# A change to a kernel

A Trainium2 kernel in raw Bass. Each change is traced through the code before it is run; then its result is given, and at the end why.

## The inputs

From the reference program:

~~~python
D_MODEL = 1024
BATCH = 1
SEQ = 256
DEPTH = 2
N_MEM = 256
EPS = 1e-6
DA_HEADS = 8
DA_HEAD_DIM = 64
DA_V_DIM = 2 * DA_HEAD_DIM
DA_WIDTH = DA_HEADS * DA_V_DIM
DA_QK_COLS = DA_HEADS * 2 * DA_HEAD_DIM
DA_LAMBDA_STD = 0.1
Q_BLOCK = 128
SSM_EXPAND = 2
SSM_INNER = SSM_EXPAND * D_MODEL
SSM_HEAD_DIM = 64
SSM_HEADS = SSM_INNER // SSM_HEAD_DIM
SSM_GROUPS = 4
SSM_STATE = 128
SSM_CONV = 5
SSM_CHUNK = 128
SSM_BC_COLS = SSM_GROUPS * SSM_STATE
SSM_CONV_CH = SSM_INNER + 2 * SSM_BC_COLS
SSM_DT_COLS = 2 * SSM_HEADS
DT_MIN = 0.001
DT_MAX = 0.1
XA_HEADS = 4
XA_HEAD_DIM = D_MODEL // XA_HEADS
XA_WIDTH = XA_HEADS * XA_HEAD_DIM
N_BRANCH = 3
GATE_COLS = N_BRANCH * D_MODEL
IN_SIZES = (DA_QK_COLS, DA_QK_COLS, DA_WIDTH, SSM_INNER, SSM_CONV_CH, SSM_DT_COLS, XA_WIDTH, GATE_COLS)
IN_COLS = sum(IN_SIZES)
BRANCH_IN = DA_WIDTH + SSM_INNER + XA_WIDTH
FFN_HIDDEN = -(-8 * D_MODEL // (3 * 256)) * 256
kernel_name = "hybrid_diffattn_bimamba2_memxattn_encoder"
~~~

The reference program's inputs, by name, type and shape:

~~~text
x: float32 [1, 256, 1024]
mem: float32 [1, 256, 1024]
mix_norm_g: float32 [2, 1024]
w_in: float32 [2, 1024, 12352]
da_lambda_q1: float32 [2, 64]
da_lambda_k1: float32 [2, 64]
da_lambda_q2: float32 [2, 64]
da_lambda_k2: float32 [2, 64]
da_subln_g: float32 [2, 128]
ssm_conv_w: float32 [2, 5, 3072]
ssm_conv_b: float32 [2, 3072]
ssm_dt_bias: float32 [2, 2, 32]
ssm_A_log: float32 [2, 2, 32]
ssm_D: float32 [2, 32]
ssm_norm_g: float32 [2, 2048]
mem_norm_g: float32 [2, 1024]
w_mem_kv: float32 [2, 1024, 2048]
w_branch: float32 [2, 4096, 1024]
w_out: float32 [2, 1024, 1024]
ffn_norm_g: float32 [2, 1024]
w_ffn_in: float32 [2, 1024, 5632]
w_ffn_out: float32 [2, 2816, 1024]
final_norm_g: float32 [1024]
~~~

## The kernel

This version passes the check below. Parts that the changes do not touch are left out, as marked.

~~~python
import math
from contextlib import ExitStack
import concourse.bass as bass
from concourse import mybir
F32 = mybir.dt.float32
F32R = mybir.dt.float32r
BF16 = mybir.dt.bfloat16
U32 = mybir.dt.uint32
ACT = mybir.ActivationFunctionType
ALU = mybir.AluOpType
AX = mybir.AxisListType
P = 128
D = 1024
T = 256
NT = T // P
KT = D // P
DEPTH = 2
EPS = 1e-6
HEADS, HALF = 8, 4
# ... lines 20 to 22 left out
HPG = SH // SG
# ... lines 24 to 34 left out
RING = 4
LOOKAHEAD = 3
UT = 2
UC = 512
# ... lines 39 to 55 left out
GROUPS = layer_groups()
FIRST_UNIT = [sum(x[2] for x in GROUPS[:i]) for i in range(len(GROUPS))]
UNITS = sum(x[2] for x in GROUPS)
# ... lines 59 to 69 left out
def layer_plan():
    plan = {engine: {} for engine in ("sp", "pe", "act", "dve", "pool")}
    def put(u, engine, kind, i=0):
        plan[engine].setdefault(u, []).append((kind, i))
    def first(kind, b):
# ... lines 75 to 83 stand in the diff
    put(5, "dve", "norm_scale")
    for b in range(4):
# ... lines 86 to 191 left out
    put(u + 2, "dve", "ffn_diag")
    put(u + 3, "pe", "ffn_row")
# ... lines 194 to 211 stand in the diff
          side_uses):
    ctx = ExitStack()
    with ctx:
        def sb(name, cols, dtype=F32):
            return ctx.enter_context(nc.sbuf_tensor(name, [P, cols], dtype))
        def sem(name):
            return ctx.enter_context(nc.semaphore(name))
        xN_t = sb("xN", NT * D)
        hH_t, hL_t = sb("hH", KT * T, F32R), sb("hL", KT * T, F32R)
        with nc.sbuf_tensor("actHf", [P, 32 * T], F32) as actHf:
# ... lines 222 to 227 left out
        wH_t, wL_t = sb("wH", RING * UT * UC, F32R), sb("wL", RING * UT * UC, F32R)
        regA, regB, scr = sb("regA", 6144), sb("regB", 6144), sb("scr", 6400)
# ... lines 230 to 234 left out
        ident = sb("ident", P)
# ... lines 236 to 240 left out
        def v3(ap, n):
            return ap.rearrange("p (a b) -> p a b", a=n)
        xN = v3(xN_t[:, :], NT)
# ... lines 244 to 246 left out
        wH = wH_t[:, :].rearrange("p (s k c) -> p s k c", s=RING, k=UT)
        wL = wL_t[:, :].rearrange("p (s k c) -> p s k c", s=RING, k=UT)
        DA_A, SSM_A, XA_A, MEM_A, MRG_A = 0, 8, 24, 24, 0
        mkT, mvN, xqT = v3(actHf[:, T * (SSM_A + 8):T * (SSM_A + 16)], KT), v3(regA[:, 2048:4096], NT), v3(regA[:, 4096:6144], KT)
        BT, CT = v3(regA[:, 0:1024], SG), v3(regA[:, 1024:2048], SG)
        xsN = [v3(actHf[:, T * (SSM_A + 4 * g):T * (SSM_A + 4 * g + 4)], NT) for g in range(SG)]
        memN, mtmp = v3(regA[:, 0:2048], NT), regA[:, 2048:4096]
        prm, hN = v3(regB[:, 2048:2432], 3), v3(regB[:, 4096:6144], NT)
        qT = [v3(regB[:, 3072 * i:3072 * i + 1024], HALF) for i in range(2)]
        kT = [v3(regB[:, 3072 * i + 1024:3072 * i + 2048], HALF) for i in range(2)]
# ... lines 257 to 262 stand in the diff
        yN = [v3(actLf[:, T * (SSM_A + 12):T * (SSM_A + 16)], HALF * NT), v3(actLf[:, T * (SSM_A + 8):T * (SSM_A + 12)], HALF * NT)]
        cin = v3(scr[:, 3584:4624], 4)
# ... lines 265 to 278 left out
        gB = scr[:, 1024:2048]
# ... lines 280 to 283 left out
        ones = onesR[:, :].bitcast(F32)
# ... lines 285 to 288 left out
        eps = small[:, 0:1]
        lam4, nlam2, sub2 = small[:, 2:6], small[:, 6:8], small[:, 8:10]
        ms, mr = small[:, 10:12], small[:, 12:14]
# ... lines 292 to 297 left out
        s4, r4 = small[:, 72:76], small[:, 76:80]
        xsum, xr, xss = small[:, 80:82], small[:, 82:84], small[:, 84:88]
        p_mem = small[:, 88:96]
        PS = [ctx.enter_context(nc.psum_tensor(f"PS{i}", [P, 1024], F32)) for i in range(2)]
        S = [ctx.enter_context(nc.psum_tensor(f"S{i}", [P, 512], F32)) for i in range(4)]
        par_in, row_in, x_in, stored = (sem(n) for n in ("par_in", "row_in", "x_in", "stored"))
        mem_in = [sem(f"mem_in{t}") for t in range(NT)]
        raw_in = [sem(f"raw_in{s}") for s in range(RING)]
        h_done = [sem(f"h_done{s}") for s in range(RING)]
        l_done = [sem(f"l_done{s}") for s in range(RING)]
        unit_used = [sem(f"unit_used{s}") for s in range(RING)]
        psum_free = [sem(f"psum_free{i}") for i in range(2)]
# ... lines 310 to 317 stand in the diff
            "sq", "sum", "std", "scaled", "turned", "h", "ready"))
        f_turned, f_high, f_ready, f_sq, f_sum, f_std, f_diag, f_row = (sem("ffn_" + n) for n in (
            "turned", "h", "ready", "sq", "sum", "std", "diag", "row"))
        sp_pace, pe_pace = sem("sp_pace"), sem("pe_pace")
        xa_sc, xa_max, xa_exp, xa_p, xa_turned, xa_copied, xa_pv, xa_h, xa_y = (sem("xa_" + n) for n in (
            "sc", "max", "exp", "p", "turned", "copied", "pv", "h", "y"))
        da_sc, da_max, da_exp, da_att, da_turned, da_copied, da_pv, da_sd, da_n, da_yt, da_h, da_y = (
            sem("da_" + n) for n in ("sc", "max", "exp", "att", "turned", "copied", "pv", "sd", "n",
# ... lines 326 to 333 left out
        rowb_in = [sem(f"rowb_in{b}") for b in range(len(RB))]
        cst_turned, cst_copied, cst_stored, log_done = (sem(n) for n in (
            "cst_turned", "cst_copied", "cst_stored", "dt_log"))
        base_ready, fwd_done = sem("dt_base"), sem("ssm_fwd")
        slope_ready = sem("slope_ready")
        prod_done, cbdiag_done, dgain_done = sem("cb_prod"), sem("cb_diag"), sem("d_gain")
        xw_done, off_done, xsd_done, y_done, sd_done, n_done, yt_done, gh_done, ssm_y = (
            sem("ssm_" + n) for n in ("xw", "off", "xsd", "y", "sd", "n", "yt", "gh", "out"))
        sg_used, br_done = sem("sg_used"), sem("br_done")
# ... lines 343 to 349 stand in the diff
        w_out_v = w_out.rearrange("l (k p) c -> l p k c", p=P)
        w_fi_v = w_ffn_in.rearrange("l (k p) (s c) -> l p k s c", p=P, s=2)
        w_fo_v = w_ffn_out.rearrange("l (k p) c -> l p k c", p=P)
        def cols(view, lay, k, col, n=UC):
            return view[lay, :, k:k + UT, col:col + n]
        def unit_source(lay, g, c):
            kind, b, _, _ = GROUPS[g]
            k = UT * c
            if kind == "mk":
                return cols(w_kv_v, lay, k, UC * b)
            if kind == "mv":
                return cols(w_kv_v, lay, k, D + UC * b)
            if kind == "down":
                return cols(w_fo_v, lay, k, UC * b)
            if kind in ("out", "outb"):
                return cols(w_out_v, lay, k + (4 if kind == "outb" else 0), UC * b)
            if kind.startswith("br"):
                first = {"br0": 0, "br1": 8, "br2": 24}[kind]
                return cols(w_br_v, lay, first + k, UC * b)
            col = {"xq": XQ0, "q": DA_Q, "k": DA_K, "v": DA_V, "xbc": XBC0, "z": Z0, "gate0": GATE0,
                   "gate1": GATE0 + D, "gate2": GATE0 + 2 * D}[kind]
# ... lines 371 to 376 stand in the diff
            u = FIRST_UNIT[g] + GROUPS[g][2] - 1
            eng.wait_ge(unit_used[u % RING], use(lay, u) + extra + 2)
        def wait_evacuated(eng, lay, kind, b):
            g = GI[kind, b]
            eng.wait_ge(psum_free[g % 2], used_after(lay, g))
# ... lines 382 to 404 left out
        def _(sp):
            def load_mem():
# ... lines 407 to 422 stand in the diff
                c = u % UNITS - FIRST_UNIT[g]
                kind, b = GROUPS[g][:2]
                sp.wait_ge(l_done[slot], n + 1)
                sp.sem_inc(sp_pace, 1)
                if kind == "ffn":
                    b = col if col is not None else b
                    dst = raw[:, slot].rearrange("p k (s c) -> p k s c", s=2)
                    for k in range(UT):
                        sp.dma_start(dst[:, k], w_fi_v[lay, :, UT * c + k, :, bass.ds(b * T, T)]
                                     ).then_inc(raw_in[slot], 16)
                elif kind == "dt":
# ... lines 434 to 440 stand in the diff
            for i, v in enumerate((lq1, lk1, lq2, lk2)):
                sp.dma_start(scr[:, 2048 + P * i:2048 + P * (i + 1)],
                             v.rearrange("l d -> (l d)").partition_broadcast(P)).then_inc(row_in, 16)
            rows3 = v3(rows[:, :], DEPTH)
# ... lines 445 to 458 stand in the diff
                    elif kind == "rows":
                        g, c, hf = tick(i)
                        if i == 0:
                            sp.wait_ge(cst_stored, 16 * lay + 16)
                            sp.wait_ge(xa_pv, XH * lay + XH)
                        elif i >= len(RF):
                            sp.wait_ge(diff_done, 16 * lay + i - len(RF) + 1)
                        if i == 1:
                            sp.sem_inc(sp_pace, 1)
# ... lines 468 to 470 left out
                        sp.sem_inc(sp_pace, 1)
# ... lines 472 to 475 left out
                        sp.dma_start(RB[i % len(RB)], cs_rows[c, q, :].partition_broadcast(P)
                                     ).then_inc(rowb_in[i % len(RB)], 16)
                each_step("sp", lambda u, g, c: load(lay, u + LOOKAHEAD), lambda g: None, lambda *s: step(lay, *s),
                          ffn_loads)
# ... lines 480 to 487 stand in the diff
            side = [0, 0, 0, 0]
            def take(lay, bank):
                pe.wait_ge(side_free[bank], lay * side_uses[bank] + side[bank] + 1)
                side[bank] += 1
            def mm(o, l, r, first, last):
                return nc.tensor.matmul(o, l, r, start=first, stop=last, skip_group_check=True)
            def turn(dst, src):
                for k in range(2):
                    for t in range(NT):
                        at = T * k + P * t
                        ins = nc.tensor.transpose(dst[:, at:at + P], src(t, k), ident[:, :])
# ... lines 499 to 505 stand in the diff
            for i in range(3):
                n = 114 if i == 2 else P
                ins = nc.tensor.transpose(PS[1][:, P * i:P * i + n], prm[0:n, i, :], ident[0:n, 0:n])
# ... lines 509 to 543 left out
            def unit(lay, u, g, c, extra_u=0, extra_g=0):
# ... lines 545 to 551 left out
                aH_, aL_, a0 = operand(kind)
                first_unit, last_unit = c == 0 and kind != "outb", c == units - 1 and kind != "out"
                if layout == "T":
                    for m in range(4):
                        for kk in range(UT):
# ... lines 557 to 561 left out
                            mm(o, w_h, aL_[:, k, :], False, False)
                    pe.wait_ge(l_done[slot], use(lay, u) + extra_u + 2)
                    for m in range(4):
                        for kk in range(UT):
# ... lines 566 to 571 stand in the diff
                            k = a0 + UT * c + kk
                            a_h, a_l = aH_[:, k, P * t:P * (t + 1)], aL_[:, k, P * t:P * (t + 1)]
                            o = dst[:, UC * t:UC * (t + 1)]
# ... lines 575 to 577 left out
                    pe.wait_ge(l_done[slot], use(lay, u) + extra_u + 2)
                    for t in range(NT):
                        for kk in range(UT):
                            a_h = aH_[:, a0 + UT * c + kk, P * t:P * (t + 1)]
# ... lines 582 to 595 left out
            def step(lay, kind, i):
# ... lines 597 to 605 left out
                elif kind == "ffn_turn":
                    pe.wait_ge(x_half, 4 * lay + 3 + i)
                    for b in range(2 * i, 2 * i + 2):
                        take(lay, b)
                        turn(S[b], lambda t, k: xN[:, t, P * (2 * b + k):P * (2 * b + k + 1)]).then_inc(f_turned, 1)
                elif kind == "ffn_row":
                    take(lay, 0)
                    pe.wait_ge(f_diag, lay + 1)
                    for t in range(NT):
# ... lines 615 to 621 stand in the diff
                        wait_evacuated(pe, lay, "mk", 1)
                    take(lay, i % 2)
# ... lines 624 to 765 left out
            for lay in range(DEPTH):
                side[:] = setup_side
# ... lines 768 to 781 stand in the diff
                act.wait_ge(unit_used[slot], n + 1)
                if GROUPS[UNIT_GROUP[u % UNITS]][0] == "dt":
                    q = slice(0, 256)
                else:
                    q = slice(0, UT * UC)
                nc.scalar.copy(wH[:, slot].rearrange("p k c -> p (k c)")[:, q],
                               raw[:, slot].rearrange("p k c -> p (k c)")[:, q]).then_inc(h_done[slot], 1)
            def evac(lay, g, extra=0):
# ... lines 790 to 804 stand in the diff
                    if n > 0:
                        act.wait_ge(conv_done, 6 * lay + n)
                    nc.scalar.copy(cin[:, :, 2:2 + T], v3(src[:, :], 4))
                    for j in range(4):
                        t = 4 * b + j
                        q = CONV_T * 2 + t
                        ins = nc.scalar.activation(conv_tile(n)[:, j, :], src[:, T * j:T * (j + 1)], ACT.Identity,
                                                   bias=p_cb[:, t:t + 1], scale=p_cw[:, q:q + 1])
                    ins.then_inc(psum_free[pair], 1)
                elif kind == "z":
                    act.wait_ge(da_pv, HEADS * lay + HALF) if b < 2 else act.wait_ge(da_sc, HEADS * lay + HEADS)
                    wait_full(act, lay, g)
                    nc.scalar.activation(zN[:, :, UC * b:UC * (b + 1)], v3(src[:, :], NT),
                                         ACT.Silu).then_inc(psum_free[pair], 1)
                elif kind.startswith("gate"):
                    wait_full(act, lay, g)
                    before = sum(x[0].startswith("br") for x in GROUPS[:g])
                    if before and kind + str(b) != "gate11":
# ... lines 823 to 844 stand in the diff
                act.wait_ge(mem_turned, b + 1 if n is None else 4 * n + 4 + b + 1)
                for k in range(2):
                    ins = nc.scalar.activation(actH[:, MEM_A + 2 * b + k, :], S[b][:, T * k:T * (k + 1)], ACT.Copy,
                                               scale=gain[:, 2 * b + k:2 * b + k + 1])
                ins.then_inc(mem_h, 1)
            def square_half(h):
                for t in range(NT):
                    nc.scalar.activation(squares[2 * h + t], xN[:, t, UC * h:UC * (h + 1)], ACT.Square,
                                         accum_out=xss[:, 2 * h + t:2 * h + t + 1])
                return act.drain()
            def high_turned(b, gain):
                for k in range(2):
                    ins = nc.scalar.activation(hH[:, 2 * b + k, :], S[b][:, T * k:T * (k + 1)], ACT.Copy,
                                               scale=gain[:, 2 * b + k:2 * b + k + 1])
# ... lines 859 to 862 left out
            def step(lay, kind, i):
# ... lines 864 to 877 left out
                elif kind == "mrg_high":
                    for b in range(2 * i, 2 * i + 2):
                        act.wait_ge(mrg_turned, 4 * lay + b + 1)
                        nc.scalar.activation(actH[:, MRG_A + 2 * b:MRG_A + 2 * b + 2, :], v3(S[b][:, :], 2),
                                             ACT.Copy, scale=0.5).then_inc(mrg_h, 1)
                elif kind == "ffn_high":
# ... lines 884 to 886 left out
                    square_half(i).then_inc(f_sq, 1)
                elif kind == "ffn_root":
# ... lines 889 to 897 stand in the diff
                        slope_tile(1)
                    b = i % 2
                    act.wait_ge(xa_max, XH * lay + i + 1)
                    for t in range(NT):
                        ins = nc.scalar.activation(sc[b][:, T * t:T * (t + 1)], S[b][:, T * t:T * (t + 1)], ACT.Exp,
                                                   bias=nmx[b][:, t:t + 1], scale=1.0 / 16.0,
                                                   accum_out=sm[b][:, t:t + 1])
                    ins.then_inc(side_free[b], 1)
# ... lines 906 to 1004 left out
                elif kind == "square":
                    g, c = i // 2, i % 2
                    act.wait_ge(y_done, 8 * lay + i + 1)
                    nc.scalar.activation(junk[:, :], zN[:, c, UC * g:UC * (g + 1)], ACT.Square,
                                         accum_out=s4[:, i % 4:i % 4 + 1])
                elif kind == "ssm_root":
                    act.drain()
                    nc.scalar.activation(r4, s4, ACT.Sqrt, bias=eps, scale=1.0 / 512).then_inc(sd_done, 1)
                elif kind == "ssm_high":
                    g, c = i // 2, i % 2
                    act.wait_ge(yt_done, 8 * lay + i + 1)
                    for j in range(4):
                        q = 4 * g + j
                        ins = nc.scalar.activation(actH[:, SSM_A + q, P * c:P * (c + 1)],
# ... lines 1019 to 1038 stand in the diff
                    kind, b = GROUPS[g][:2]
                    if kind == "ffn":
                        hidden(lay, g, slice(2 * b * T, (2 * b + 2) * T))
                def ffn_loop(g):
                    u0 = FIRST_UNIT[g]
                    with act.Fori(0, FFN_LOOP) as i:
                        for c in range(8):
                            split_h(lay, u0 + c + LOOKAHEAD, 2 * i)
# ... lines 1047 to 1058 stand in the diff
            nc.gpsimd.memset(eps, EPS)
            pool.drain()
            nc.gpsimd.affine_select(out=ident[:, :], in_=ident[:, :], compare_op=ALU.not_equal, fill=1.0, base=0,
                                    pattern=[[-1, P]], channel_multiplier=1)
            pool.drain().then_inc(ident_ready, 1)
# ... lines 1064 to 1071 left out
            nc.gpsimd.iota(scr[:, 3072:3584], pattern=[[P, NT], [-1, T]], base=0, channel_multiplier=1,
                           allow_small_or_imprecise_dtypes=True)
# ... lines 1074 to 1080 stand in the diff
                pool.wait_ge(h_done[slot], n + 1)
                nc.gpsimd.tensor_tensor(wL[:, slot].rearrange("p k c -> p (k c)")[:, q],
                                        raw[:, slot].rearrange("p k c -> p (k c)")[:, q],
                                        wH[:, slot].rearrange("p k c -> p (k c)")[:, q].bitcast(F32),
                                        ALU.subtract).then_inc(l_done[slot], 1)
            def step(lay, kind, i):
# ... lines 1087 to 1099 left out
                elif kind == "skip":
# ... lines 1101 to 1107 left out
                    nc.gpsimd.tensor_tensor(v3(xsd[i % 2], HPG), v3(xsN[g][:, c, :], HPG),
                                            dgain[:, SH * c + HPG * g:SH * c + HPG * (g + 1)].unsqueeze(2)
                                            .broadcast_to([P, HPG, DH]),
# ... lines 1111 to 1117 stand in the diff
                        for c in range(8):
                            split_l(lay, u0 + c + LOOKAHEAD, 2 * i)
# ... lines 1120 to 1129 left out
        def _(dve):
            v = nc.vector
            for s in range(RING):
                dve.sem_inc(l_done[s], 1)
            for i in range(4):
                dve.sem_inc(side_free[i], 1)
# ... lines 1136 to 1142 stand in the diff
                dve.wait_ge(h_done[slot], n + 1)
                v.tensor_tensor(wL[:, slot].rearrange("p k c -> p (k c)")[:, q],
                                raw[:, slot].rearrange("p k c -> p (k c)")[:, q],
                                wH[:, slot].rearrange("p k c -> p (k c)")[:, q].bitcast(F32),
                                ALU.subtract).then_inc(l_done[slot], 1)
# ... lines 1148 to 1153 left out
            def params(lay):
# ... lines 1155 to 1159 left out
                v.tensor_copy(p_ssm, par[:, bass.ds(lay * 16 + 336, 16)])
                v.tensor_copy(p_sub, sub2[:, bass.ds(lay, 1)])
# ... lines 1162 to 1174 stand in the diff
                for k in range(2):
                    q = 2 * b + k
                    ins = low(actL[:, MEM_A + q, :], S[b][:, T * k:T * (k + 1)], actH[:, MEM_A + q, :], g[:, q:q + 1])
                ins.then_inc(side_free[b], 1)
                dve.drain().then_inc(mem_ready, 1)
            def evac(lay, g, extra=0):
                kind, b = GROUPS[g][:2]
                pair = g % 2
                src = PS[pair]
                cols = slice(UC * b, UC * (b + 1))
                if kind.startswith("br"):
# ... lines 1186 to 1194 left out
                    else:
                        v.scalar_tensor_tensor(v3(sig, NT), v3(sig, NT), 1.0, v3(src[:, :], NT), ALU.add, ALU.mult
                                               ).then_inc(psum_free[pair], 1)
                        if kind == "br2":
                            dve.drain().then_inc(br_done, 1)
                        else:
                            dve.drain()
                            v.tensor_tensor(mrg[:, :, cols], mrg[:, :, cols], v3(sig, NT), ALU.add)
                            dve.drain().then_inc(sg_used, 1)
# ... lines 1204 to 1209 stand in the diff
                                    ).then_inc(psum_free[pair], 1)
                    dve.drain().then_inc(x_half, 1)
            def hidden(lay, g, tile, extra=0):
                pair = g % 2
# ... lines 1214 to 1226 left out
            def sum_halves(done):
                v.tensor_tensor(xsum, xss[:, 0:2], xss[:, 2:4], ALU.add)
                dve.drain().then_inc(done, 1)
# ... lines 1230 to 1235 left out
            def step(lay, kind, i):
# ... lines 1237 to 1264 left out
                elif kind == "ffn_diag":
                    dve.wait_ge(f_std, lay + 1)
                    v.reciprocal(xr, xsum)
                    dve.drain()
# ... lines 1269 to 1278 stand in the diff
                    v.tensor_reduce(mx[b][:, 0:2], v3(S[b][:, :], 2), AX.X, ALU.max)
                    dve.drain()
                    v.tensor_scalar(nmx[b][:, 0:2], mx[b][:, 0:2], -1.0 / 16.0, None, ALU.mult).then_inc(xa_max, 1)
# ... lines 1282 to 1447 left out
                elif kind == "ssm_low":
# ... lines 1449 to 1451 left out
                    for j in range(4):
                        q = 4 * g + j
                        at = slice(P * c, P * (c + 1))
                        ins = low(actL[:, SSM_A + q, at], S[bank][:, P * j:P * (j + 1)], actH[:, SSM_A + q, at],
                                  p_ssm[:, q:q + 1])
                    ins.then_inc(side_free[bank], 1)
# ... lines 1458 to 1460 left out
                v.tensor_copy(t[:, :], scr[:, 2560 + P * i:2560 + P * (i + 1)])
            dve.drain().then_inc(ones_ready, 1)
# ... lines 1463 to 1477 stand in the diff
            dve.drain()
            v.tensor_reduce(lam4, scr[:, 4096:4352].rearrange("p (a c) -> p a c", a=4), AX.X, ALU.add)
# ... lines 1480 to 1486 left out
            for lay in range(DEPTH):
                v.tensor_scalar(nlam2[:, lay:lay + 1], nlam2[:, lay:lay + 1], -lambda_init(lay), None, ALU.add)
# ... lines 1489 to 1495 stand in the diff
                    kind, b = GROUPS[g][:2]
                    if kind == "ffn":
                        if b == 0:
                            dve.wait_ge(f_row, lay + 1)
                            v.tensor_copy(rstd, S[0][:, 0:T]).then_inc(side_free[0], 1)
# ... lines 1501 to 1504 left out
                def ffn_loop(g):
                    u0 = FIRST_UNIT[g]
                    with dve.Fori(0, FFN_LOOP) as i:
                        for c in range(8):
                            split_l(lay, u0 + c + LOOKAHEAD, 2 * i)
# ... lines 1510 to 1524 stand in the diff
def kernel(**inputs):
    import numpy as _np
# ... lines 1527 to 1539 left out
~~~

## The check

Each version is built for the chip and then run in the instruction-level simulator with its race detector on. The run must end, and the outputs must be finite and agree with the reference within bounds. A version can fail by a data race, a semaphore race, a deadlock, NaN or inf, wrong values, a read of memory that it has not written, or a refusal by the build. The simulator fills memory that was never written with NaN and refuses most reads of bytes that still belong to an earlier tile.

## Change 1, to the kernel above

~~~diff
--- before.py
+++ after.py
@@ -75,9 +75,13 @@
         return FIRST_UNIT[GI[kind, b]]
     late = {("q", 0): 1, ("z", 0): 2, ("k", 1): 1, ("z", 2): 1, ("v", 0): 2, ("xbc", 1): 1, ("z", 3): 2}
     for g, (kind, b, units, _) in enumerate(GROUPS):
-        if kind in ("mk", "mv", "xq", "q", "k", "v", "xbc", "z", "gate0", "gate1", "gate2"):
+        if kind == "mk":
+            put(FIRST_UNIT[g] + units, "dve", "mk", g)
+        if kind in ("mv", "xq", "q", "k", "v", "xbc", "z", "gate0", "gate1", "gate2"):
             put(FIRST_UNIT[g] + units + late.get((kind, b), 0), "act", "evac", g)
     put(1, "dve", "params")
+    put(2, "pe", "mem_row")
+    put(3, "dve", "mem_row")
     put(2, "act", "norm_square")
     put(3, "dve", "norm_sum")
     put(4, "act", "norm_root")
@@ -194,18 +198,19 @@
     u = first("down", 0)
     put(u, "sp", "mem_load")
     put(u + 6, "act", "mem_stats")
-    put(u + 7, "dve", "mem_scale")
+    put(u + 7, "dve", "mem_rstd")
     for b in range(4):
         put(u + 9 + 2 * b, "pe", "mem_turn", b)
         put(u + 10 + 2 * b, "act", "mem_high", b)
         put(u + 10 + 2 * b, "dve", "mem_low", b)
+    put(first("down", 1) + 9, "dve", "fin_bias")
     return plan
 PLAN = layer_plan()
 def pool_splits(u):
     u %= UNITS
     mixing = FIRST_UNIT[GI["xbc", 5]] <= u < FIRST_UNIT[GI["gate1", 1]]
     return u % 2 == 1 and u >= 2 * RING and not mixing
-SIDE_USES = [29, 25, 29, 22]
+SIDE_USES = [30, 25, 29, 22]
 PAR_LOADS, ROW_LOADS = 7, 7
 def build(nc, x, mem, mix_norm_g, w_in, lq1, lk1, lq2, lk2, subln_g, conv_w, conv_b, dt_bias, A_log, D_skip,
           ssm_norm_g, mem_norm_g, w_mem_kv, w_branch, w_out, ffn_norm_g, w_ffn_in, w_ffn_out, final_norm_g, out,
@@ -257,6 +262,8 @@
         vN = [v3(regB[:, 3072 * i + 2048:3072 * i + 3072], NT) for i in range(2)]
         zN, mrg = v3(regB[:, 0:4096], NT), v3(regB[:, 4096:6144], NT)
         rdiag, rstd = v3(regB[:, 2048:2304], NT), regB[:, 2304:2560]
+        mdiag, mrow = v3(regB[:, 2560:2816], NT), regB[:, 2816:3072]
+        fin = mrg
         squares = [regB[:, UC * i:UC * (i + 1)] for i in range(2 * NT)]
         sc = [scr[:, 1024 * i:1024 * (i + 1)] for i in range(2)]
         attT = v3(scr[:, 2048:2560], NT)
@@ -310,8 +317,8 @@
         side_free = [sem(f"side_free{i}") for i in range(4)]
         tri_ready, ident_ready, ones_ready = sem("tri_ready"), sem("ident_ready"), sem("ones_ready")
         par_turned, lam_sum, lam_exp = (sem(n) for n in ("par_turned", "lam_sum", "lam_exp"))
-        mem_scaled, mem_turned, mem_h, mem_ready, mem_std = (sem(n) for n in (
-            "mem_scaled", "mem_turned", "mem_h", "mem_ready", "mem_std"))
+        mem_diag, mem_bcast, mem_turned, mem_h, mem_ready, mem_std = (sem(n) for n in (
+            "mem_diag", "mem_bcast", "mem_turned", "mem_h", "mem_ready", "mem_std"))
         par_ready = sem("par_ready")
         x_half = sem("x_half")
         sq_done, sum_done, std_done, hn_done, h_turned, hh_done, h_ready = (sem("norm_" + n) for n in (
@@ -343,7 +350,9 @@
         mrg_sum, mrg_turned, mrg_h, mrg_ready = (sem("mrg_" + n) for n in ("sum", "turned", "h", "ready"))
         gate_scaled, gate_done, up_done, hid_h, hid_ready = (sem(n) for n in (
             "gate_scaled", "gate_done", "up_done", "hid_h", "hid_ready"))
-        fin_in, fin_sq, fin_sum, fin_std, fin_done = (sem("fin_" + n) for n in ("in", "sq", "sum", "std", "done"))
+        down_half = sem("down_half")
+        fin_in, fin_sq, fin_bias, fin_x, fin_std, fin_rstd, fin_done = (sem("fin_" + n) for n in (
+            "in", "sq", "bias", "x", "std", "rstd", "done"))
         w_in_v = w_in.rearrange("l (k p) c -> l p k c", p=P)
         w_kv_v = w_mem_kv.rearrange("l (k p) c -> l p k c", p=P)
         w_br_v = w_branch.rearrange("l (k p) c -> l p k c", p=P)
@@ -371,6 +380,8 @@
             return cols(w_in_v, lay, k, col + UC * b)
         def use(lay, u):
             return lay * (UNITS // RING) + u // RING
+        def past_end(lay, u):
+            return lay == DEPTH - 1 and u >= UNITS
         def used_after(lay, g):
             return lay * (NGROUPS // 2) + g // 2 + 2
         def wait_full(eng, lay, g, extra=0):
@@ -407,16 +418,9 @@
                 for t in range(NT):
                     sp.dma_start(memN[:, t, :], mem[0, P * t:P * (t + 1), :]).then_inc(mem_in[t], 16)
             load_mem()
-            sp.dma_start(prm[0:120, 0:DEPTH, :], conv_w.rearrange("l t (c q) -> (t c) l q", q=P)).then_inc(par_in, 16)
-            sp.dma_start(prm[120:128, 0:DEPTH, :], mem_norm_g.rearrange("l (c q) -> c l q", q=P)
-                         ).then_inc(par_in, 16)
-            at = 0
-            for v in (conv_b, mix_norm_g, ffn_norm_g, ssm_norm_g):
-                src = v.rearrange("l (c q) -> (l c) q", q=P)
-                sp.dma_start(prm[at:at + src.shape[0], 2, :], src).then_inc(par_in, 16)
-                at += src.shape[0]
-            sp.dma_start(prm[112:114, 2, :], subln_g).then_inc(par_in, 16)
             def load(lay, u, extra=0, col=None):
+                if past_end(lay, u):
+                    return
                 slot = u % RING
                 n = use(lay, u) + extra
                 g = UNIT_GROUP[u % UNITS]
@@ -434,7 +438,7 @@
                     dst = raw[:, slot].rearrange("p k c -> p (k c)")[:, 0:256].rearrange("p (k c) -> p k c", k=4)
                     sp.dma_start(dst, w_in_v[lay, :, 4 * c:4 * c + 4, DT0:DT0 + 64]).then_inc(raw_in[slot], 32)
                 else:
-                    src = unit_source(1 - lay if u >= UNITS else lay, g, c)
+                    src = unit_source(lay + u // UNITS, g, c)
                     sp.dma_start(raw[:, slot], src).then_inc(raw_in[slot], 32)
             for u in range(3):
                 load(0, u)
@@ -445,14 +449,14 @@
             for at, n, v in ((0, 64, dt_bias.rearrange("l a b -> l (a b)")),
                              (64, 64, A_log.rearrange("l a b -> l (a b)")), (128, SH, D_skip)):
                 sp.dma_start(rows3[:, :, at:at + n], v.partition_broadcast(P)).then_inc(row_in, 16)
-            with sp.Fori(0, DEPTH) as lay:
+            for lay in range(DEPTH):
                 def ffn_loads(g):
                     u0 = FIRST_UNIT[g]
                     with sp.Fori(0, FFN_LOOP) as i:
                         for c in range(8):
                             load(lay, u0 + c + LOOKAHEAD, 2 * i, FFN_FIRST + 2 * i + (c + LOOKAHEAD) // 4)
                 def step(lay, kind, i):
-                    if kind == "mem_load":
+                    if kind == "mem_load" and lay < DEPTH - 1:
                         sp.wait_ge(y_done, 8 * lay + 8)
                         sp.sem_inc(sp_pace, 1)
                         load_mem()
@@ -480,8 +484,8 @@
             sp.wait_ge(hid_ready, N_FFN * DEPTH)
             sp.dma_start(gB, final_norm_g.partition_broadcast(P)).then_inc(fin_in, 16)
             for t in range(NT):
-                sp.wait_ge(fin_done, t + 1)
-                sp.dma_start(out[0, P * t:P * (t + 1), :], xN[:, t, :]).then_inc(stored, 16)
+                sp.wait_ge(fin_done, 2 * t + 2)
+                sp.dma_start(out[0, P * t:P * (t + 1), :], fin[:, t, :]).then_inc(stored, 16)
             sp.wait_ge(stored, 32)
         @block.tensor
         def _(pe):
@@ -499,7 +503,9 @@
                 return ins
             def mem_turn(n, b):
                 take(0 if n is None else n, b)
-                pe.wait_ge(mem_scaled, 1 if n is None else n + 2)
+                if b == 0:
+                    for t in range(NT):
+                        pe.wait_ge(mem_in[t], 16 if n is None else 16 * (n + 2))
                 turn(S[b], lambda t, k: memN[:, t, P * (2 * b + k):P * (2 * b + k + 1)]).then_inc(mem_turned, 1)
             pe.wait_ge(ident_ready, 1)
             pe.wait_ge(par_in, 16 * PAR_LOADS)
@@ -566,6 +572,18 @@
                             w_l = wL[:, slot, kk, P * m:P * (m + 1)]
                             ins = mm(dst[:, T * m:T * (m + 1)], w_l, aH_[:, a0 + UT * c + kk, :], False,
                                      last_unit and kk == UT - 1)
+                elif kind == "down" and b == 1 and last_unit and lay == DEPTH - 1:
+                    pe.wait_ge(l_done[slot], use(lay, u) + extra_u + 2)
+                    for t in range(NT):
+                        for kk in range(UT):
+                            k = a0 + UT * c + kk
+                            a_h, a_l = aH_[:, k, P * t:P * (t + 1)], aL_[:, k, P * t:P * (t + 1)]
+                            o = dst[:, UC * t:UC * (t + 1)]
+                            mm(o, a_h, wH[:, slot, kk, :], False, False)
+                            mm(o, a_l, wH[:, slot, kk, :], False, False)
+                            ins = mm(o, a_h, wL[:, slot, kk, :], False, kk == UT - 1)
+                        if t == 0:
+                            ins.then_inc(down_half, 1)
                 elif layout == "N":
                     for t in range(NT):
                         for kk in range(UT):
@@ -615,7 +633,14 @@
                         ins = mm(S[0][:, P * t:P * (t + 1)], ones, rdiag[:, t, :], True, True)
                     ins.then_inc(f_row, 1)
                 elif kind == "mem_turn":
-                    mem_turn(lay, i)
+                    if lay < DEPTH - 1:
+                        mem_turn(lay, i)
+                elif kind == "mem_row":
+                    take(lay, 0)
+                    pe.wait_ge(mem_diag, lay + 1)
+                    for t in range(NT):
+                        ins = mm(S[0][:, P * t:P * (t + 1)], ones, mdiag[:, t, :], True, True)
+                    ins.then_inc(mem_bcast, 1)
                 elif kind == "xa_scores":
                     if i == 0:
                         wait_evacuated(pe, lay, "xq", 1)
@@ -768,14 +793,25 @@
                 each_step("pe", lambda u, g, c: unit(lay, u, g, c), lambda g: None, lambda *s: step(lay, *s),
                           lambda g: ffn_units(lay, g))
                 counted = [n - m for n, m in zip(side, setup_side)]
-            build.counted = counted
+                assert lay == DEPTH - 1 or counted == side_uses, counted
         @block.scalar
         def _(act):
+            act.dma_start(prm[0:120, 0:DEPTH, :], conv_w.rearrange("l t (c q) -> (t c) l q", q=P)).then_inc(par_in, 16)
+            act.dma_start(prm[120:128, 0:DEPTH, :], mem_norm_g.rearrange("l (c q) -> c l q", q=P)
+                         ).then_inc(par_in, 16)
+            at = 0
+            for v in (conv_b, mix_norm_g, ffn_norm_g, ssm_norm_g):
+                src = v.rearrange("l (c q) -> (l c) q", q=P)
+                act.dma_start(prm[at:at + src.shape[0], 2, :], src).then_inc(par_in, 16)
+                at += src.shape[0]
+            act.dma_start(prm[112:114, 2, :], subln_g).then_inc(par_in, 16)
             for s in range(RING):
                 act.sem_inc(unit_used[s], 1)
             act.sem_inc(x_half, 2)
             rows3 = v3(rows[:, :], DEPTH)
             def split_h(lay, u, extra=0):
+                if past_end(lay, u):
+                    return
                 slot = u % RING
                 n = use(lay, u) + extra
                 act.wait_ge(raw_in[slot], 32 * (n + 1))
@@ -790,15 +826,20 @@
                 kind, b = GROUPS[g][:2]
                 pair = g % 2
                 src = PS[pair]
-                if kind in ("mk", "xq", "q", "k", "mv", "v"):
+                if kind in ("xq", "q", "k"):
                     wait_full(act, lay, g)
-                    if layout_of(kind) == "T":
-                        dst = {"mk": mkT, "xq": xqT}[kind][:, 4 * b:4 * b + 4, :] if kind in ("mk", "xq") else (
-                            qT if kind == "q" else kT)[b]
-                        nc.scalar.copy(dst, v3(src[:, :], 4)).then_inc(psum_free[pair], 1)
-                    else:
-                        dst = mvN[:, :, UC * b:UC * (b + 1)] if kind == "mv" else vN[b]
-                        nc.scalar.copy(dst, v3(src[:, :], NT)).then_inc(psum_free[pair], 1)
+                    dst = xqT[:, 4 * b:4 * b + 4, :] if kind == "xq" else (qT if kind == "q" else kT)[b]
+                    nc.scalar.copy(dst, v3(src[:, :], 4)).then_inc(psum_free[pair], 1)
+                elif kind == "v":
+                    wait_full(act, lay, g)
+                    nc.scalar.copy(vN[b], v3(src[:, :], NT)).then_inc(psum_free[pair], 1)
+                elif kind == "mv":
+                    act.wait_ge(mem_diag, lay + 1)
+                    wait_full(act, lay, g)
+                    for t in range(NT):
+                        ins = nc.scalar.activation(mvN[:, t, UC * b:UC * (b + 1)], src[:, UC * t:UC * (t + 1)], ACT.Copy,
+                                                   scale=mr[:, t:t + 1])
+                    ins.then_inc(psum_free[pair], 1)
                 elif kind == "xbc":
                     wait_full(act, lay, g)
                     n = CONV_ORDER.index(b)
@@ -823,22 +864,17 @@
                         act.wait_ge(sg_used, 6 * lay + before)
                     tile = sg1[b] if kind == "gate1" else sg
                     nc.scalar.activation(tile, src[:, :], ACT.Tanh, scale=0.5).then_inc(psum_free[pair], 1)
-            def layout_of(kind):
-                return "N" if kind in ("mv", "v") else "T"
             def hidden(lay, g, tile, extra=0):
                 n = N_FFN * lay + (g - GI["ffn", 0]) + 2 * extra
                 act.wait_ge(gate_scaled, n + 1)
                 nc.scalar.activation(sg[:, 0:512], sg[:, 0:512], ACT.Silu).then_inc(gate_done, 1)
                 act.wait_ge(up_done, n + 1)
                 nc.scalar.copy(actH_t[:, tile], hid).then_inc(hid_h, 1)
-            def mem_stats(n):
-                if n is None:
-                    act.wait_ge(ident_ready, 1)
-                    nc.scalar.activation(mr[:, 0:1], eps, ACT.Sqrt)
-                for t in range(NT):
-                    act.wait_ge(mem_in[t], 16 if n is None else 16 * (n + 2))
-                    nc.scalar.activation(mtmp[:, D * t:D * (t + 1)], memN[:, t, :], ACT.Square,
-                                         accum_out=ms[:, t:t + 1])
+            def mem_square(n, t):
+                act.wait_ge(mem_in[t], 16 if n is None else 16 * (n + 2))
+                nc.scalar.activation(mtmp[:, D * t:D * (t + 1)], memN[:, t, :], ACT.Square,
+                                     accum_out=ms[:, t:t + 1])
+            def mem_root():
                 act.drain()
                 nc.scalar.activation(mr, ms, ACT.Sqrt, bias=eps, scale=1.0 / D).then_inc(mem_std, 1)
             def mem_high(n, b, gain):
@@ -889,9 +925,13 @@
                     act.wait_ge(f_sum, lay + 1)
                     nc.scalar.activation(xsum, xsum, ACT.Sqrt, bias=eps, scale=1.0 / D).then_inc(f_std, 1)
                 elif kind == "mem_stats":
-                    mem_stats(lay)
+                    if lay < DEPTH - 1:
+                        for t in range(NT):
+                            mem_square(lay, t)
+                        mem_root()
                 elif kind == "mem_high":
-                    mem_high(lay, i, p_mem)
+                    if lay < DEPTH - 1:
+                        mem_high(lay, i, p_mem)
                 elif kind == "xa_exp":
                     if i == 0:
                         slope_tile(0)
@@ -1019,20 +1059,23 @@
                                                    S[SSM_BANK[i]][:, P * j:P * (j + 1)], ACT.Copy,
                                                    scale=p_ssm[:, q:q + 1])
                     ins.then_inc(gh_done, 1)
-            mem_stats(None)
+            act.wait_ge(ident_ready, 1)
+            nc.scalar.activation(mr[:, 0:1], eps, ACT.Sqrt)
+            mem_square(None, 0)
+            act.wait_ge(par_ready, 1)
             for b in range(4):
-                if b != 1:
-                    split_h(0, (b + 1) // 2)
-                if b == 0:
-                    act.wait_ge(par_ready, 1)
                 mem_high(None, b, par[:, 120:128])
+                if b < 3:
+                    split_h(0, b)
+            mem_square(None, 1)
+            mem_root()
             act.dma_start(xN, x.rearrange("b (t p) d -> p (b t) d", p=P)).then_inc(x_in, 16)
             act.wait_ge(row_in, 16 * ROW_LOADS)
             nc.scalar.activation(rows3[:, :, 64:128], rows3[:, :, 64:128], ACT.Exp)
             act.wait_ge(lam_sum, 1)
             nc.scalar.activation(lam4, lam4, ACT.Exp)
             act.drain().then_inc(lam_exp, 1)
-            with act.Fori(0, DEPTH) as lay:
+            for lay in range(DEPTH):
                 def unit(u, g, c):
                     split_h(lay, u + LOOKAHEAD)
                 def group_end(g):
@@ -1047,12 +1090,18 @@
                             if c % 4 == 3:
                                 hidden(lay, g + c // 4, hidden_tiles(i, c), i)
                 each_step("act", unit, group_end, lambda *s: step(lay, *s), ffn_loop)
-            for h in range(2):
-                act.wait_ge(x_half, 4 * DEPTH + 1 + h)
-                done = square_half(h)
-            done.then_inc(fin_sq, 1)
-            act.wait_ge(fin_sum, 1)
-            nc.scalar.activation(xsum, xsum, ACT.Sqrt, bias=eps, scale=1.0 / D).then_inc(fin_std, 1)
+            act.wait_ge(x_half, 4 * DEPTH + 1)
+            square_half(0).then_inc(fin_sq, 1)
+            act.wait_ge(fin_bias, 1)
+            for t in range(NT):
+                act.wait_ge(fin_x, t + 1)
+                nc.scalar.activation(squares[2 + t], xN[:, t, UC:2 * UC], ACT.Square, accum_out=xss[:, 2 + t:3 + t])
+                act.drain()
+                nc.scalar.activation(xsum[:, t:t + 1], xss[:, 2 + t:3 + t], ACT.Sqrt, bias=s4[:, t:t + 1],
+                                     scale=1.0 / D).then_inc(fin_std, 1)
+            for t in range(NT):
+                act.wait_ge(fin_rstd, t + 1)
+                nc.scalar.activation(fin[:, t, 0:UC], fin[:, t, 0:UC], ACT.Copy, scale=xr[:, t:t + 1]).then_inc(fin_done, 1)
         @block.gpsimd
         def _(pool):
             nc.gpsimd.memset(ident[:, :], 0.0)
@@ -1074,7 +1123,7 @@
             pool.drain().then_inc(tri_ready, 1)
             def split_l(lay, u, extra=0):
                 slot = u % RING
-                if not pool_splits(u):
+                if not pool_splits(u) or past_end(lay, u):
                     return
                 n = use(lay, u) + extra
                 q = slice(0, 256 if GROUPS[UNIT_GROUP[u % UNITS]][0] == "dt" else UT * UC)
@@ -1111,7 +1160,7 @@
                                             ALU.mult).then_inc(xsd_done, 1)
             for u in range(LOOKAHEAD):
                 split_l(0, u)
-            with pool.Fori(0, DEPTH) as lay:
+            for lay in range(DEPTH):
                 def ffn_loop(g):
                     u0 = FIRST_UNIT[g]
                     with pool.Fori(0, FFN_LOOP) as i:
@@ -1136,7 +1185,7 @@
             dve.sem_inc(psum_free[0], 1)
             def split_l(lay, u, extra=0):
                 slot = u % RING
-                if pool_splits(u):
+                if pool_splits(u) or past_end(lay, u):
                     return
                 n = use(lay, u) + extra
                 q = slice(0, 256 if GROUPS[UNIT_GROUP[u % UNITS]][0] == "dt" else UT * UC)
@@ -1162,13 +1211,13 @@
                 v.tensor_copy(p_nlam, nlam2[:, bass.ds(lay, 1)])
                 v.tensor_copy(lrow[:, :], rows[:, bass.ds(lay * 160, 160)])
                 dve.drain()
-            def mem_scale(n):
+            def mem_rstd(n):
                 dve.wait_ge(mem_std, 1 if n is None else n + 2)
                 v.reciprocal(mr, mr)
                 dve.drain()
                 for t in range(NT):
-                    v.tensor_scalar(memN[:, t, :], memN[:, t, :], mr[:, t:t + 1], None, ALU.mult)
-                dve.drain().then_inc(mem_scaled, 1)
+                    v.tensor_scalar(mdiag[:, t, :], ident[:, :], mr[:, t:t + 1], None, ALU.mult)
+                dve.drain().then_inc(mem_diag, 1)
             def mem_split(n, b, g):
                 at = b + 1 if n is None else 4 * n + 4 + b + 1
                 dve.wait_ge(mem_h, at)
@@ -1204,6 +1253,15 @@
                             dve.drain().then_inc(mrg_sum, 1)
                 elif kind == "out":
                     dve.sem_inc(psum_free[pair], 1)
+                elif kind == "down" and b == 1 and lay == DEPTH - 1:
+                    for t in range(NT):
+                        if t == 0:
+                            dve.wait_ge(down_half, 1)
+                        else:
+                            wait_full(dve, lay, g)
+                        v.tensor_tensor(xN[:, t, cols], xN[:, t, cols], src[:, UC * t:UC * (t + 1)], ALU.add)
+                        dve.drain().then_inc(fin_x, 1)
+                        v.tensor_tensor(fin[:, t, cols], xN[:, t, cols], gB[:, cols], ALU.mult)
                 elif kind in ("outb", "down"):
                     wait_full(dve, lay, g)
                     v.tensor_tensor(xN[:, :, cols], xN[:, :, cols], v3(src[:, :], NT), ALU.add
@@ -1269,10 +1327,28 @@
                     for t in range(NT):
                         v.tensor_scalar(rdiag[:, t, :], ident[:, :], xr[:, t:t + 1], None, ALU.mult)
                     dve.drain().then_inc(f_diag, 1)
-                elif kind == "mem_scale":
-                    mem_scale(lay)
+                elif kind == "mem_rstd":
+                    if lay < DEPTH - 1:
+                        mem_rstd(lay)
                 elif kind == "mem_low":
-                    mem_split(lay, i, p_mem)
+                    if lay < DEPTH - 1:
+                        mem_split(lay, i, p_mem)
+                elif kind == "fin_bias" and lay == DEPTH - 1:
+                    dve.wait_ge(fin_sq, 1)
+                    v.tensor_scalar(s4[:, 0:2], xss[:, 0:2], 1.0 / D, EPS, ALU.mult, ALU.add)
+                    dve.drain().then_inc(fin_bias, 1)
+                    dve.wait_ge(fin_in, 16)
+                    v.tensor_tensor(fin[:, :, 0:UC], xN[:, :, 0:UC], gB[:, 0:UC].unsqueeze(1).broadcast_to([P, NT, UC]),
+                                    ALU.mult)
+                elif kind == "mem_row":
+                    dve.wait_ge(mem_bcast, lay + 1)
+                    v.tensor_copy(mrow, S[0][:, 0:T]).then_inc(side_free[0], 1)
+                    dve.drain()
+                elif kind == "mk":
+                    b = GROUPS[i][1]
+                    wait_full(dve, lay, i)
+                    v.tensor_tensor(mkT[:, 4 * b:4 * b + 4, :], v3(PS[i % 2][:, :], 4),
+                                    mrow.unsqueeze(1).broadcast_to([P, 4, T]), ALU.mult).then_inc(psum_free[i % 2], 1)
                 elif kind == "xa_max":
                     b = i % 2
                     dve.wait_ge(xa_sc, XH * lay + i + 1)
@@ -1463,15 +1539,15 @@
             v.tensor_scalar(scr[:, 3584:4096], scr[:, 3072:3584], -1.0, None, ALU.mult)
             dve.drain()
             v.tensor_tensor(dist[:, :], scr[:, 3072:3584], scr[:, 3584:4096], ALU.max)
-            mem_scale(None)
             dve.wait_ge(par_turned, 1)
             v.tensor_copy(par[:, 0:370], PS[1][:, 0:370])
             dve.drain().then_inc(psum_free[1], 1)
             dve.sem_inc(par_ready, 1)
             for b in range(4):
-                if b != 1:
-                    split_l(0, (b + 1) // 2)
                 mem_split(None, b, par[:, 120:128])
+                if b < 3:
+                    split_l(0, b)
+            mem_rstd(None)
             dve.wait_ge(row_in, 16 * ROW_LOADS)
             lam = scr[:, 2048:2560].rearrange("p (a q c) -> p a q c", a=2, q=2)
             v.tensor_tensor(v3(scr[:, 4096:4352], 2), lam[:, :, 0, :], lam[:, :, 1, :], ALU.mult)
@@ -1489,7 +1565,7 @@
                 v.tensor_scalar(sub2[:, lay:lay + 1], par[:, 368 + lay:369 + lay], 1.0 - lambda_init(lay), None,
                                 ALU.mult)
             dve.drain()
-            with dve.Fori(0, DEPTH) as lay:
+            for lay in range(DEPTH):
                 def unit(u, g, c):
                     split_l(lay, u + LOOKAHEAD)
                 def group_end(g):
@@ -1510,15 +1586,12 @@
                             if c % 4 == 3:
                                 hidden(lay, g + c // 4, hidden_tiles(i, c), i)
                 each_step("dve", unit, group_end, lambda *s: step(lay, *s), ffn_loop)
-            dve.wait_ge(fin_sq, 1)
-            sum_halves(fin_sum)
-            dve.wait_ge(fin_std, 1)
-            v.reciprocal(xr, xsum)
-            dve.drain()
-            dve.wait_ge(fin_in, 16)
             for t in range(NT):
-                v.scalar_tensor_tensor(xN[:, t, :], xN[:, t, :], xr[:, t:t + 1], gB, ALU.mult, ALU.mult
-                                       ).then_inc(fin_done, 1)
+                dve.wait_ge(fin_std, t + 1)
+                v.reciprocal(xr[:, t:t + 1], xsum[:, t:t + 1])
+                dve.drain().then_inc(fin_rstd, 1)
+                v.tensor_scalar(fin[:, t, UC:2 * UC], fin[:, t, UC:2 * UC], xr[:, t:t + 1], None, ALU.mult
+                                ).then_inc(fin_done, 1)
 _INS = ["x", "mem", "mix_norm_g", "w_in", "da_lambda_q1", "da_lambda_k1", "da_lambda_q2", "da_lambda_k2",
         "da_subln_g", "ssm_conv_w", "ssm_conv_b", "ssm_dt_bias", "ssm_A_log", "ssm_D", "ssm_norm_g", "mem_norm_g",
         "w_mem_kv", "w_branch", "w_out", "ffn_norm_g", "w_ffn_in", "w_ffn_out", "final_norm_g"]
~~~

### Trace

1. The diff in order:
- Plan: `mk` evacuation moves to DVE, `mem_row` is added on PE and DVE, `mem_scale` becomes `mem_rstd`, `fin_bias` is added, and SIDE_USES[0] goes from 29 to 30.
- Buffers: `mdiag` is regB 2560:2816, `mrow` is regB 2816:3072, and `fin` is `mrg` (regB 4096:6144).
- Semaphores: mem_diag, mem_bcast, down_half, fin_bias, fin_x and fin_rstd are added.
- SP: parameter loads leave, `past_end` is added, the layer loop becomes Python, and stores read `fin` after fin_done 2t+2.
- PE: raw `memN` is transposed, `mem_row` is added, and the last down unit is ordered by t.
- ACT: parameter DMAs arrive, `mv` is scaled by mr, setup is reordered, and the final norm is split.
- Pool: the Python loop and `past_end`.
- DVE: diagonal, row copy, `mk` evacuation, fused last down evacuation and the final scaling.

2. Do the parameter loads still total 7? On ACT there are two for conv_w and mem_norm_g, four in the loop, and one for subln_g. That gives 112, the value PE waits for with `16 * PAR_LOADS`. The rows are 48+16+16+32 = 112, and subln fills 112:114. Every prm row read is written under the same name.

3. Can setup lock up? ACT squares tile 0, waits par_ready, then alternates `mem_high` and `split_h(0, b)` for b = 0, 1, 2. DVE raises par_ready after par_turned, then follows mem_h with `split_l(0, b)`. PE needs only mem_in 16, the ident/parameter waits and side_free 1, which DVE raises at its start. ACT's `mem_root` follows mem_high(3), and DVE's `mem_rstd(None)` comes last. There is no cycle. `eps` is ready because the pool memset and drain precede ident_ready.

4. Is the deferred memory norm algebraically right? Per-token scaling commutes with the projection. For values, `scale=mr[:, t:t + 1]` scales token partitions after mem_diag lay+1. For keys, tokens lie on the free axis; ones times diag(mr) puts mr[token] on each partition, and mrow is broadcast over four tiles. Both forms agree with normalising first.

5. Who orders `mdiag` and `mrow`? DVE writes mdiag, drains and increments mem_diag. PE waits 1 in layer 0 and 2 in layer 1; the second increment comes from mem_rstd(0). DVE waits mem_bcast, copies 256 columns, and drains before the `mk` steps. vN[0], regB 2048:3072, overlaps both, but its matmuls need earlier PSUM evacuations, which include DVE's mk increments. prm ends at 2432, and rstd at 2560. The later mem_rstd(0) comes in down, after zN has been consumed. These accesses close.

6. Does the extra S[0] use upset the side count? mem_row takes bank 0 once per layer, and the copy frees it once, so 29+1 = 30. Layer 1 starts from 30 plus the setup count. The last layer skips mem_turn, but no later layer relies on its count, and the assert excludes it. `xa_scores` still waits on both xq 1 and mk 1.

7. Does skipping past the end leave a wait? Loads, both splits and the last mem steps share the last-layer condition. mem_in reaches 32, which mem_turn(0) and mem_square(0) require. The layer-0 lookahead still loads layer 1 through `lay + u // UNITS`.

8. Can `fin_bias` deadlock? It stands at unit 9 of down 1. The down groups have 22/2 = 11 units, so the last lookahead split is at unit 7. ACT can therefore leave its loop. x_half is 2+4+2 = 8 after outb in layer 1, and down 0 makes it 9, the value ACT awaits. SP can reach the gB load after hid_ready. No dependency on a later DVE step appears.

9. Is the early down read a PSUM conflict? PE finishes t=0 in columns 0:512 and increments down_half, then writes t=1 in columns 512:1024. Each is 2048 bytes, one bank. DVE reads only bank 0 after down_half and waits for the full group before bank 1. The Trainium skill's PSUM page makes bank by quadrant the collision unit, so the different banks close this. The unit's left-out lines hold the binding of `b`; nothing printed contradicts it.

10. Final statistics: s4 is ss0/D+EPS, and ACT adds ss1/D before Sqrt. fin_x counts 1, 2, fin_std 1, 2 and fin_rstd 1, 2, each from one engine. DVE writes fin's upper half before its later reciprocal and drain, and ACT's lower half was written before the same chain. These reads are initialised and ordered.

11. Which increments meet `sp.wait_ge(fin_done, 2 * t + 2)`? ACT increments after lower half 0 (call it A0), then lower half 1 (A1). DVE increments after upper half 0 (V0), then upper half 1 (V1). For t=0 the threshold is 2, and A0 plus V0 are intended.

12. Does anything hold V1 behind A0? DVE's t=1 pass waits `fin_std, t + 1`, that is 2. ACT issues both fin_std increments in its first loop, before it waits fin_rstd for A0. DVE can raise fin_rstd to 1, perform V0, pass fin_std 2, calculate the second reciprocal, raise fin_rstd to 2 and perform V1. No DVE wait names fin_done or any signal issued after A0. So V0+V1 reaches 2 while A0 is running. A0+A1 is also possible before V0, because fin_rstd 1 and 2 both lead ACT onward and fin_rstd 2 does not wait for SP; DVE program order does place V0's issue before the second reciprocal, with a drain after it, so that second combination is closed.

13. What follows from V0+V1? SP may start `out[0, 0:128, :]` from fin[:, 0, :] while ACT still writes fin[:, 0, 0:512]. The architecture page of the Trainium skill says engines run independently and synchronise through semaphores; ACT and DVE queue order supplies no cross-engine edge. For t=1 the threshold is 4, which needs all four increments, so that wait closes. The fault is the wait at 2.

14. Ranking: the arithmetic, setup and PSUM changes hold on the printed lines. The first met fault is the shared fin_done count, where different sets of increments satisfy the same wait. It also exposes a possible data race on fin, but the ambiguous wait precedes the DMA. The forecast is a semaphore race at SP's first final-store wait.

Verdict before the run: it fails with a semaphore race (chance of passing: 8 in 100).

### Result

The version failed with a semaphore race.

~~~text
SemaphoreRace: SP (I-1616) waits for semaphore $245 fin_done >= 2, which can be met by DVE (I-15726) (incremented it to 1), Activation (I-12906) (incremented it to 2) and also by DVE (I-15726) (incremented it to 1), DVE (I-15730) (incremented it to 4): on hardware the wait may pass after either.
~~~

## Trying a fix

Step 12 found it: in the message, DVE I-15726 and I-15730 are V0 and V1, Activation I-12906 is A0, and `fin_done >= 2` is SP's t=0 wait. A repair needs one count per engine; DVE's existing `fin_x` can carry V0 and V1.

~~~diff
--- before.py
+++ after.py
@@ -485,5 +485,6 @@
             sp.dma_start(gB, final_norm_g.partition_broadcast(P)).then_inc(fin_in, 16)
             for t in range(NT):
-                sp.wait_ge(fin_done, 2 * t + 2)
+                sp.wait_ge(fin_done, t + 1)
+                sp.wait_ge(fin_x, NT + t + 1)
                 sp.dma_start(out[0, P * t:P * (t + 1), :], fin[:, t, :]).then_inc(stored, 16)
             sp.wait_ge(stored, 32)
@@ -1592,5 +1593,5 @@
                 dve.drain().then_inc(fin_rstd, 1)
                 v.tensor_scalar(fin[:, t, UC:2 * UC], fin[:, t, UC:2 * UC], xr[:, t:t + 1], None, ALU.mult
-                                ).then_inc(fin_done, 1)
+                                ).then_inc(fin_x, 1)
 _INS = ["x", "mem", "mix_norm_g", "w_in", "da_lambda_q1", "da_lambda_k1", "da_lambda_q2", "da_lambda_k2",
         "da_subln_g", "ssm_conv_w", "ssm_conv_b", "ssm_dt_bias", "ssm_A_log", "ssm_D", "ssm_norm_g", "mem_norm_g",
~~~

ACT alone now raises `fin_done` to 1 and 2; DVE alone raises `fin_x` to 1 to 4, with V0 and V1 as 3 and 4. ACT's waits for `fin_x` 1 and 2 stay exact, since V0 follows both counted increments in DVE order. SP waits for both halves of each tile, and no semaphore is added. The remaining risk is a hidden fault after SP's first wait, where only the two stores are left. Chance of passing: 90 in 100.

The patched version passed the check.

The pass confirms the cause: each of SP's two waits now counts one engine's increments in program order. The patch cures the fault without extra order and gives up nothing; it was not run on a chip. "A repair needs one count per engine" is too strong, since one semaphore per tile, waited to 2, would also do. "Only the two stores are left" omits the t=1 waits and the `stored` wait.

## Why change 1 failed

For a wait for at least a count, an increment that it did not count but that could stand in for a counted one is safe only when ordered after the wait or after the increments that it did count. The second DVE scaling is ordered after neither SP's wait nor ACT's first scaling. This rule is that of the check's tools.

Before the change DVE alone incremented `fin_done`, once per tile in program order, so a count named its tile.

A chip can be harmed: the store for t=0 may read a lower half that ACT has not scaled yet. How often that happens is not run; the start latency of the DMA may hide it.

The trace in hindsight. The forecast was right, and by the real cause. Steps 12 and 13 decided it and hold: step 12 first calls the pair of ACT's two increments possible before DVE's first scaling, which is false, and rightly closes it in the same sentence, and step 13 rightly closes the wait for t=1.

The possible data race on `fin` in step 14 is the same missing order; the patched version removes it. That version keeps the deferred norm, side counts and early down read, so its pass settles those doubts for the check. Steps 5 and 9 leaned partly on left-out lines: the group order, and the binding of `b`.

To carry over. When a change makes two engines increment one semaphore and a wait needs only part of the sum, check whether an increment of a later trip can stand in for a counted one; each uncounted increment that could must be ordered after the wait or after the increments that the wait counts.
